# A change to a kernel

A Trainium2 kernel in raw Bass. Each change is traced through the code before it is run; then its result is given, and at the end why.

## The inputs

From the reference program:

~~~python
D_MODEL = 1024
BATCH = 1
SEQ = 512
DEPTH = 2
N_Q_HEADS = 8
N_KV_HEADS = 2
HEAD_DIM = 64
Q_GROUP = N_Q_HEADS // N_KV_HEADS
WINDOW = 128
BLOCK = 128
ROPE_THETA = 500000.0
ROT_DIM = HEAD_DIM // 4
ATTN_WIDTH = N_Q_HEADS * HEAD_DIM
KV_WIDTH = N_KV_HEADS * HEAD_DIM
NEG_INF = -1e30
CONV_WIDTH = D_MODEL // 2
CONV_K = 3
SSM_WIDTH = D_MODEL // 2
SSM_GROUP = 16
SSM_GROUPS = SSM_WIDTH // SSM_GROUP
SSM_STATE = 64
DT_MIN = 1e-3
DT_MAX = 1e-1
N_BRANCH = 3
GATE_WIDTH = N_BRANCH * D_MODEL
FFN_HIDDEN = -(-8 * D_MODEL // (3 * 256)) * 256
NORM_EPS = 1e-6
IN_SIZES = (ATTN_WIDTH, KV_WIDTH, KV_WIDTH, CONV_WIDTH, CONV_WIDTH, CONV_WIDTH, SSM_WIDTH, GATE_WIDTH)
IN_COLS = sum(IN_SIZES)
IN_SPLITS = tuple(int(v) for v in np.cumsum(IN_SIZES)[:-1])
DEPTH_2 = 1
V_DIM = 2 * HEAD_DIM
N_HEADS = D_MODEL // V_DIM
D_QK = 2 * N_HEADS * HEAD_DIM
D_V = N_HEADS * V_DIM
D_CONV = D_MODEL
CONV_WIDTH_2 = 31
D_FF = 4 * D_MODEL
N_BRANCH_2 = 2
N_MOD = 6
Q_BLOCK = 128
def setup_inputs(seed=0):
    out = dict(first_inputs(seed))
    for name, value in second_inputs(seed + 1).items():
        if name != "x":
            out[name + "_2"] = value
    return out
def setup_inputs(seed=0):
    import zlib
    import numpy as np
    out = dict(_drawn_inputs(seed))
    spreads = {}
    factors = {'ssm_a_re': 200.0,
     'lambda_q2_2': 8.0,
     'lambda_k2_2': 8.0,
     'b_gate': 4.754,
     'attn_sinks': 3.469,
     'ssm_a_im': 40.224,
     'ssm_b_re': 55.024,
     'ssm_b_im': 55.296,
     'ssm_c_re': 56.288,
     'ssm_c_im': 55.144,
     'ssm_log_dt': 44.096}
    for name, (base, spread) in spreads.items():
        noise = np.random.default_rng([zlib.crc32(name.encode()), seed]).standard_normal(out[name].shape)
        drawn = base * np.exp(spread * noise) if base else spread * noise
        out[name] = __import__('jax').numpy.asarray(drawn.astype(out[name].dtype))
    for name, factor in factors.items():
        out[name] = (out[name] * factor).astype(out[name].dtype)
    return out
~~~

## The kernel

This version passes the check below. Parts that the changes do not touch are left out, as marked.

~~~python
import concourse.bass as bass
from concourse import mybir
from contextlib import ExitStack, contextmanager
import itertools
import math
F32 = mybir.dt.float32
F32R = mybir.dt.float32r
ALU = mybir.AluOpType
ACT = mybir.ActivationFunctionType
AX = mybir.AxisListType
P = 128
T = 512
NB = T // P
D = 1024
KD = D // P
# ... lines 16 to 18 left out
SLOTS = 4
AHEAD = SLOTS - 1
# ... lines 21 to 68 left out
    def done(self, ins):
        ins.then_inc(self.sem, 1)
        self.k += 1
        self.eng.wait_ge(self.sem, self.base + self.k)
# ... lines 73 to 83 left out
def build(nc, d):
    with ExitStack() as top:
# ... lines 86 to 99 left out
        ones = sb(top, "ones", [P, 2])
        pick = ones[:, 1:2]
# ... lines 102 to 113 left out
        ps = top.enter_context(nc.psum_tensor("ps", [P, 8, T], F32))
# ... lines 115 to 153 left out
        before = [0]
# ... lines 155 to 177 left out
        def multiply_unit(pe, u, outs, rhs, first, last, turn0=0, only=None, ready=None, between=None,
# ... lines 179 to 183 left out
            for o, out in enumerate(outs):
                if only is not None and o != only:
                    continue
# ... lines 187 to 206 left out
        def dve_add_squares(dve, steps, sq, before=0, turn=0):
# ... lines 208 to 212 left out
        def pe_sum(pe, sq, bank, sem_in=None, value=0, n_sq=1):
            if sem_in is not None:
                pe.wait_ge(sem_in, value)
            for n in range(NB):
                for kt in range(n_sq):
                    ins = pe.matmul(ps[:, bank, n:n + 1], sq[:, kt, n * P:(n + 1) * P], ones[:, 0:1],
                                    start=kt == 0, stop=kt == n_sq - 1)
            ins.then_inc(sums_done, 1)
        def dve_mean(dve, bank, turn, c_mean, width=NB, div=D):
# ... lines 222 to 226 left out
        def pe_spread(pe, src, bank, sem_in, turn):
            pe.wait_ge(sem_in, turn + 1)
            for n in range(NB):
                ins = pe.matmul(ps[:, bank, n * P:(n + 1) * P], src[:, n:n + 1].to_broadcast([P, P]), ident[:, :],
# ... lines 231 to 290 left out
        def order1():
# ... lines 292 to 294 left out
            groups += [("gc", 0), ("co", 0), ("gc", 1), ("co", 1), ("kv", 0), ("q", 0), ("q", 1)]
            for p in range(2, 4):
                groups += [("gc", p), ("co", p)]
# ... lines 298 to 346 left out
        c7_free = sem("c7_free")
# ... lines 348 to 390 left out
        row_copied = sem("row_copied")
        y_scaled = sem("y_scaled")
        x_renewed = sem("x_renewed")
        h_scaled = sem("h_scaled")
# ... lines 395 to 410 left out
        ada_step = sem("ada_step")
        ada_used = sem("ada_used")
        ada_full = sem("ada_full")
        ada_parts = sem("ada_parts")
        ada_kept = sem("ada_kept")
        ada_in = [sem(f"ada_in{k}") for k in range(2)]
        squared, mixed, m1_kept, s_made = lag_full, c_powers, b_powers, lags_done
        t_made, t_round, t_rest = bu_half, bu_full, ssm_x
        piece_hi, piece_used, lo_pool, lo_dve = ssm_y, ssm_y_free, arg_done, frac_done
        pair_in = [trig_done, turns_done]
# ... lines 421 to 426 stand in the diff
            parts, part_kept]
        in_ffn = [sem("ffn_" + n) for n in (
            'x_ready', 'row_kept', 'scaled', 'next_hi', 'next_square', 'dve_step', 'squares', 'square_sum',
            'sums_done', 'mean_done', 'rstd_done', 'spread', 'normed', 'h_hi_done', 'h_lo_done', 'x_done',
            'x_done_odd', 'pair_scaled', 'parts', 'part_kept')]
        ffn_sems = [s for s in all_sems if s not in slot_sems and s not in mixer_sems]
        spill = nc.dram_tensor("x_spill", (P, KD * T), F32, kind="Internal").ap()
        def first_of_mixer1(l, n):
            p, i = divmod(n, 2)
# ... lines 436 to 445 left out
        def mixer1(l, loaded, rounded, following):
# ... lines 447 to 449 left out
            with ExitStack() as st:
# ... lines 451 to 498 left out
                def emptied(eng, gi):
                    eng.wait_ge(acc_free[gi % 2], gi // 2 + 1)
                with nc.Block(no_gpsimd_drain=True) as block:
                    @block.sync
                    def _(sp):
# ... lines 504 to 522 left out
                        for gi, (name, p) in enumerate(G1):
# ... lines 524 to 532 left out
                            else:
                                at = {"u": IN_U, "kv": IN_K, "q": IN_Q, "cc": IN_CC, "cx": IN_CX, "cb": IN_CB,
                                      "gc": IN_G + D, "ga": IN_G, "gs": IN_G + 2 * D}[name] + 256 * p
# ... lines 536 to 540 left out
                    def _(pool):
                        fractions_at = {START1[SINES_AT_0 + 1]: 0}
                        fractions_at.update({START1[gi] + AHEAD: ct for gi, ct in ANGLES_AT.items() if ct})
                        for un in range(UNITS1 + AHEAD):
                            if un == SLOTS:
                                pool_rsqrt(pool, 0)
                            if un in fractions_at:
                                pool.wait_ge(arg_done, fractions_at[un] + 1)
                                pool.tensor_tensor(arg, argr, arg, ALU.subtract).then_inc(frac_done, 1)
                            if un >= (rounded if l else 2):
                                rest_unit(pool, un)
                    @block.tensor
                    def _(pe):
                        def rotate(i, src):
                            if i >= 2:
                                pe.wait_ge(c7_free, i - 1)
                            pe.matmul(ps[:, 7 - i % 2, :], rot[:, :], src, start=True, stop=True).then_inc(c7_full, 1)
                        def matrices(ct):
# ... lines 559 to 561 left out
                            for part in range(2):
                                for n in range(STEP - 1):
                                    for j in range(4):
                                        s = 4 * ct + j
                                        pe.matmul(ps[32 * j:32 * j + 32, 6 + part, n * P:(n + 1) * P],
                                                  LAM[STEP - 2 - n][part][:, l, s:s + 1].to_broadcast([P, 32]), ident[:, :],
# ... lines 568 to 640 left out
                        for gi, (name, p) in enumerate(G1):
# ... lines 642 to 644 left out
                            if 0 <= a < 8:
                                if a == 0:
                                    pe.wait_ge(kdup, 32)
                                    pe.wait_ge(c7_free, 6)
                                    pe.wait_ge(ssm_y_free, SSM_TILES)
                                scores(a)
                            if gi >= 2:
                                emptied(pe, gi - 2)
# ... lines 653 to 713 left out
                            if gi == KV_AT + 2:
                                emptied(pe, KV_AT)
# ... lines 716 to 721 left out
                            if KV_AT + 3 <= gi <= KV_AT + 4:
                                p0 = gi - KV_AT - 3
                                emptied(pe, KV_AT + 1 + p0)
# ... lines 725 to 727 left out
                    def _(act):
                        step = Count(act, act_step)
                        ahead = [rounded]
                        def prefetch(n):
                            while ahead[0] < min(n, UNITS1 + AHEAD):
# ... lines 733 to 832 left out
                        for gi, (name, p) in enumerate(G1):
# ... lines 834 to 843 left out
                            prefetch(START1[gi] + 1 + AHEAD)
# ... lines 845 to 852 left out
                            if gi == KV_AT + 4:
                                act.wait_ge(c7_free, 1)
# ... lines 855 to 860 left out
                            if name not in HALF:
                                prefetch(START1[gi] + 2 + AHEAD)
                            src = banks(gi)
                            if name == "mx" and p:
                                if p == 1:
                                    full(act, at1[("so", 3)])
                                emptied(act, gi - 1)
                                act_next(act, range(2 * p - 2, 2 * p), next_gain, b_hi, [a_hi_32[:, 4, :]] + MS, lambda kt: None)
                            if name in ("q", "cc", "kv"):
# ... lines 870 to 874 left out
                                else:
                                    if name == "cc" and p == 1:
                                        emptied(act, at1[("cx", 0)])
                                    act.activation(q[:, two, :] if name == "q" else cc, src, ACT.Copy).then_inc(done, 1)
                            elif name in ("gc", "ga", "gs"):
                                full(act, gi)
                                dst = {"gc": gconv, "ga": ga[:, two, :], "gs": gs[:, two, :]}[name]
                                if name == "gc" and p:
                                    emptied(act, gi - 1)
                                if name == "ga" and p == 0:
                                    act.wait_ge(ssm_x, SSM_TILES)
                                if name == "gs" and p == 0:
                                    act.wait_ge(ssm_y, SSM_TILES)
                                    emptied(act, at1[("co", 3)])
                                    act.wait_ge(ys_done, 4)
                                b = {"ga": 0, "gc": 8, "gs": 16}[name] + 2 * p
# ... lines 891 to 894 left out
                            elif name == "cb":
                                emptied(act, gi)
# ... lines 897 to 907 left out
                    def _(dve):
                        step = Count(dve, dve_step)
                        tt, ts, stt = dve.tensor_tensor, dve.tensor_scalar, dve.scalar_tensor_tensor
                        pd = Count(dve, par_dve)
                        if l == 0:
                            step.done(dve.memset(ones[:, :], 1.0))
# ... lines 914 to 921 left out
                        def turn_angles():
                            step.done(ts(NN, TH, 1.0 / TWO_PI, ROUND, ALU.mult, ALU.add))
                            step.done(ts(NN, NN, ROUND, None, ALU.subtract))
                            for c in (PI_HI, PI_MID, PI_LO):
                                step.done(stt(TH, NN, -c, TH, ALU.mult, ALU.add))
                            step.done(ts(TH, TH, 1.0 / TWO_PI, 0.5, ALU.mult, ALU.min))
                            step.done(ts(TAU, TH, -0.5, None, ALU.max))
                            step.done(ts(TH, TAU, 0.25, None, ALU.add))
                            step.done(ts(NN, TH, ROUND, None, ALU.add))
                            pd.done(stt(PHC, NN, ROUND, TH, ALU.subtract, ALU.subtract))
                            step.done(ts(biases[:, :, 0:24], both_layers("b_gate", 24), 0.5, None, ALU.mult))
                            step.done(ts(TAU4, TAU, 4.0, None, ALU.mult))
                            step.done(ts(TH, TAU4, ROUND, None, ALU.add))
                            step.done(ts(TH, TH, ROUND, None, ALU.subtract))
# ... lines 936 to 953 left out
                        def input_factors():
# ... lines 955 to 961 left out
                            step.done(ts(LR, LAM[0][0], -1.0, None, ALU.add))
# ... lines 963 to 981 left out
                            times([g_powers[:, part, :, :, 1:STEP].rearrange("p l s n -> p n l s") for part in range(2)],
                                  [f.unsqueeze(1).to_broadcast(shape) for f in copies[0:2]],
# ... lines 984 to 1021 left out
                        def scale_u(p):
                            emptied(dve, p)
                            both = u[:, 2 * p:2 * p + 2, :]
                            Count(dve, scaled, p).done(
                                tt(both, both, trig[:, 0, 0:T].unsqueeze(1).to_broadcast([P, 2, T]), ALU.mult))
# ... lines 1027 to 1034 left out
                        def turns(ct):
                            if ct:
                                dve.wait_ge(trig_done, ct)
                            td.done(tt(arg[:, 0:T].rearrange("p (j c) -> p j c", j=4),
                                       trow[:, :].unsqueeze(1).to_broadcast([P, 4, NC]),
                                       TAU4[:, l, 4 * ct:4 * ct + 4].unsqueeze(2).to_broadcast([P, 4, NC]), ALU.mult))
# ... lines 1041 to 1044 left out
                        def c_matrices(ct):
# ... lines 1046 to 1049 left out
                            c_re, c_im = (cT[:, r, ct, :].rearrange("p (j h) -> p j h", j=4).unsqueeze(2).to_broadcast(shape)
                                          for r in range(2))
                            g_re, g_im = (gk[:, r, j, :].unsqueeze(3).to_broadcast(shape) for r in range(2))
# ... lines 1053 to 1061 left out
                        def b_matrices(ct):
                            dve.wait_ge(lag_full, ct + 1)
                            shape = [P, STEP - 1, P]
                            b_re, b_im = (bT[:, r, ct, :].unsqueeze(1).to_broadcast(shape) for r in range(2))
# ... lines 1066 to 1086 left out
                        def states(ct):
# ... lines 1088 to 1092 left out
                            sin2, cos2 = (sines_t[:, f, :, :].unsqueeze(1).to_broadcast(wide) for f in range(2))
# ... lines 1094 to 1098 left out
                            for j in range(4):
                                mag = MAG4[:, l, 4 * ct + j:4 * ct + j + 1].to_broadcast([P, NC])
# ... lines 1101 to 1111 left out
                        def gelu_start(ct):
# ... lines 1113 to 1117 left out
                            step.done(ts(yw, yw, 0.044715, 1.0, ALU.mult, ALU.add))
# ... lines 1119 to 1122 left out
                        c7 = Count(dve, c7_free)
# ... lines 1124 to 1132 left out
                        def softmax(a):
# ... lines 1134 to 1139 left out
                            mask = band[:, lo:].unsqueeze(1).to_broadcast([P, 4, 2 * P - lo])
# ... lines 1141 to 1145 left out
                            step.done(ts(att[:, 1, :], att[:, 0, :], -1.0, None, ALU.mult))
# ... lines 1147 to 1150 left out
                            pr_ready.done(tt(part, part, att[:, 5, :].unsqueeze(2).to_broadcast([P, 4, 2 * P - lo]), ALU.mult))
# ... lines 1152 to 1158 left out
                        def short_conv(p):
                            for i in range(2):
                                w = [pcol("conv_w", 4 * j + 2 * p + i) for j in range(3)]
                                step.done(ts(conv[:, i, :], z[:, i, 0:T], w[0], None, ALU.mult))
# ... lines 1163 to 1165 left out
                        for gi, (name, p) in enumerate(G1):
# ... lines 1167 to 1200 left out
                            if name == "cx":
                                full(dve, gi)
                                emptied(dve, gi - 1)
# ... lines 1204 to 1210 left out
                            elif name == "co":
                                full(dve, gi)
                                emptied(dve, gi - 1)
                                freed(stt(m[:, two, :], gconv, 1.0, src, ALU.add, ALU.mult))
                            elif name in ("ao", "so"):
                                gate = {"ao": ga, "so": gs}[name][:, two, :]
                                full(dve, gi)
                                emptied(dve, at1[({"ao": "ga", "so": "gs"}[name], p)])
# ... lines 1219 to 1226 left out
                            elif name == "gl":
                                emptied(dve, gi)
# ... lines 1229 to 1238 left out
        def ffn1_first(l, loaded, rounded, following):
# ... lines 1240 to 1254 left out
            with ExitStack() as st:
# ... lines 1256 to 1266 left out
                with nc.Block(no_gpsimd_drain=True) as block:
# ... lines 1268 to 1311 left out
                    def _(pool):
# ... lines 1313 to 1319 left out
                        for n in range(last_u - per, total + AHEAD):
                            rest_unit(pool, n)
                    @block.tensor
                    def _(pe):
# ... lines 1324 to 1368 left out
                        for b in range(ADA_BLOCKS):
                            g = slice(32 * (b % 4), 32 * (b % 4) + 32)
                            ins = pe.matmul(ps[g, 4 + b // 4, :], ones[:, 0:1].to_broadcast([P, 32]),
# ... lines 1372 to 1443 left out
                    def _(dve):
                        step = Count(dve, dve_step)
                        tt, ts, stt = dve.tensor_tensor, dve.tensor_scalar, dve.scalar_tensor_tensor
# ... lines 1447 to 1454 left out
                        def add_ada(block):
                            out = ada_sums[:, bass.ds(block * ADA_W, ADA_W)]
                            for kt in range(KD):
# ... lines 1458 to 1460 left out
                                if kt == 0:
                                    ada_steps.done(ts(out, src, w, None, ALU.mult))
# ... lines 1463 to 1489 left out
                        rstd_row = row[:, :].unsqueeze(1).to_broadcast([P, 2, T])
# ... lines 1491 to 1493 left out
                        step.done(ts(c_col[:, 2, :], c_col[:, 1, :], 0.5, None, ALU.mult))
# ... lines 1495 to 1530 left out
        def ffn1_last(l, loaded, rounded, following):
# ... lines 1532 to 1556 left out
            with ExitStack() as st:
# ... lines 1558 to 1577 left out
                with nc.Block(no_gpsimd_drain=True) as block:
# ... lines 1579 to 1627 left out
                    def _(pool):
# ... lines 1629 to 1656 left out
                        for n in range(units, units + AHEAD):
                            rest_unit(pool, n)
                    @block.tensor
                    def _(pe):
# ... lines 1661 to 1766 left out
                        for kt in range(KD):
                            pe.wait_ge(next_square, kt + 1)
                            for n, w in enumerate((ones[:, 0:1], g_squared[:, kt:kt + 1])):
                                strip = 2 * (kt % 2) + n
                                ins = pe.matmul(ps[32 * strip:32 * strip + 32, 0, :], w.to_broadcast([P, 32]), a_hi_32[:, kt, :],
# ... lines 1772 to 1869 left out
                    def _(dve):
                        step = Count(dve, dve_step)
                        tt, ts, stt = dve.tensor_tensor, dve.tensor_scalar, dve.scalar_tensor_tensor
# ... lines 1873 to 1914 left out
                        rstd_row = row[:, :].unsqueeze(1).to_broadcast([P, 2, T])
# ... lines 1916 to 1982 left out
        def ffn2(hid, act_in, sums_w, raw_d, spare):
# ... lines 1984 to 1996 left out
            late = (4, 5, 6, 7, 0, 1, 2, 3)
# ... lines 1998 to 2060 left out
            def gpsimd(pool):
                for n in range(AHEAD, SLOTS):
# ... lines 2063 to 2170 left out
            def scalar(act):
# ... lines 2172 to 2224 left out
                for n, kt in enumerate(late):
# ... lines 2226 to 2232 left out
            def vector(dve):
# ... lines 2234 to 2316 left out
                def add_square(n):
                    dve.wait_ge(squares, n + 1)
                    (Count(dve, square_sum) if n == KD - 2 else step).done(
                        tt(sq[:, 4, :], sq[:, 4, :], sq[:, late[n], :], ALU.add))
# ... lines 2321 to 2335 left out
                row = ps[:, SPREAD_BANK, :].unsqueeze(1).to_broadcast([P, 2, T])
# ... lines 2337 to 2342 left out
        def order2():
# ... lines 2344 to 2346 left out
            for name in ("q", "k", "v", "gc", "ga", "cv", "wo"):
# ... lines 2348 to 2351 left out
        at2 = {g: i for i, g in enumerate(G2)}
        COL2 = {"ua": 0, "ub": D, "q": 2 * D, "k": 3 * D, "v": 4 * D, "gc": 5 * D, "ga": 6 * D}
        CONV_AT = 2
        SIDE_TAPS = 6
        FIRST_SIDE = TAPS - SIDE_TAPS
        TAP_BANK = 5
        FIRST_BANK = 4
        LN_AT = 18
        ITEMS2 = [(h, n) for h in range(HEADS2) for n in range(NB)]
        SUM_UNIT = 1.0 / T
        HALVES = 4
        N_STEPS = len(ITEMS2) + 3
        def halves_from(gi, half, values):
            return {divmod(HALVES * gi + half + n, HALVES): v for n, v in enumerate(values)}
# ... lines 2366 to 2374 stand in the diff
        HEAD_BANK = [4, 6, 4, 6, 5, 7, 4, 6]
        KEEP_AT = {(LN_AT, 1): (0, SUM_BANK), (LN_AT + 1, 3): (1, SUM_BANK), (CV3 - 2, 3): (2, 4), (CV3 - 1, 3): (3, 5)}
        def mixer2(st, loaded, rounded, following):
            h_hi, h_lo = a_hi, a_lo
            q, k, gc = b_hi_32, b_lo_32, c_pair_32
            pr = sb(st, "m_pr", [P, 2, 2, T])
            pt = sb(st, "m_pt", [P, 2, T])
            par = sb(st, "m_par", [P, NP2_COLS])
            small = sb(st, "m_small", [P, 88])
            with ExitStack() as first:
# ... lines 2385 to 2392 left out
            vT = gc
# ... lines 2394 to 2405 left out
            kept, first_row = pt[:, 0, :], pt[:, 1, :]
            y_weighted = k[:, 2, :]
            ON_POOL = (5, 6, 7)
# ... lines 2409 to 2416 left out
            tap_sum, tap_prod = gc[:, 4, :], [gc[:, 5 + m, :] for m in range(3)]
# ... lines 2418 to 2424 left out
            def emptied(eng, gi):
                eng.wait_ge(acc_free[gi % 2], gi // 2 + 1)
            def sync(sp):
# ... lines 2428 to 2439 left out
                for gi in range(len(G2)):
# ... lines 2441 to 2444 left out
                    if gi == at2[("wo", 0)]:
# ... lines 2446 to 2450 left out
            def gpsimd(pool):
                pool_steps, roped = Count(pool, pool_step), Count(pool, rope_done)
                summed = Count(pool, tap_summed)
                for un in range(UNITS2 + AHEAD):
                    if un == 0:
# ... lines 2456 to 2459 left out
                    half = (un - 1) // 2 - CONV_AT
                    if un % 2 == 0 and 0 <= half < 2 * KD:
                        for m in range(3):
                            if half % 2 == 0 and m == 0:
                                if half:
                                    pool.wait_ge(conv_done, half)
                                continue
# ... lines 2467 to 2470 left out
                    if un % 2 == 1 and 11 <= un // 2 <= 18:
                        i = un // 2 - 11
                        dst = (q if i < 4 else k)[:, 2 * (i % 4):2 * (i % 4) + 2, :]
                        emptied(pool, 8 + i)
                        for o in range(2):
                            pool.wait_ge(rope_sin, 2 * i + o + 1)
                            pool_steps.done(pool.tensor_tensor(dst[:, o, :], dst[:, o, :], cos_t, ALU.mult))
                            roped.done(pool.tensor_tensor(dst[:, o, :], dst[:, o, :], pt[:, o, :], ALU.add))
                    if un == 2 * (LN_AT + 3) + 1:
                        pool_rsqrt(pool, 1)
                    if un in (2 * CV3 + 2, 2 * CV3 + 4):
                        r = (un - 2 * CV3 - 2) // 2
                        these = slice(16 * r, 16 * r + 16)
                        pool.wait_ge(mean_done, 3 + r)
                        pool.tensor_tensor(rstd[:, these], rstd[:, these], neg_half[:, these], ALU.pow)\
# ... lines 2486 to 2507 stand in the diff
                pe.wait_ge(picks_made, 1)
                for n in range(NB):
                    ins = pe.matmul(ps[:, SUM_BANK, n:NB + n + 1:NB], a_lo_32[:, 0, n * P:(n + 1) * P], strip_picks,
                                    start=True, stop=True)
                ins.then_inc(sums_done, 1)
                pe_spread(pe, rstd[:, NB:2 * NB], SPREAD_BANK, rstd_done, 0)
                h = [(h_hi[:, i, :], h_lo[:, i, :]) for i in range(KD)]
                def scores(i):
                    hd, n = ITEMS2[i]
# ... lines 2517 to 2552 left out
                def sum_parts(src, tiles, bank):
                    for n, kt in enumerate(tiles):
                        g = slice(32 * (n % 4), 32 * (n % 4) + 32)
                        ins = pe.matmul(ps[g, bank, :], ones[:, 0:1].to_broadcast([P, 32]), src[:, kt, :],
# ... lines 2557 to 2568 left out
                def spread_head(hd):
# ... lines 2570 to 2581 left out
                    for n in range(NB):
                        i = 16 * (hd // 4) + 4 * n + hd % 4
                        ins = pe.matmul(ps[:, bank, n * P:(n + 1) * P],
                                        rstd[:, i:i + 1].to_broadcast([P, P]), ident[:, :], start=True, stop=True)
# ... lines 2586 to 2588 left out
                def wo_sums():
                    one = ones[:, 0:1].to_broadcast([P, 32])
# ... lines 2591 to 2593 left out
                    for t in (6, 7):
# ... lines 2595 to 2601 left out
                        ins = strip(2, gain_post[:, t:t + 1].to_broadcast([P, 32]), ga[:, t, :], False, t == 7)
                    ins.then_inc(parts, 1)
                for gi, (name, p) in enumerate(G2):
                    if gi >= 2:
                        emptied(pe, gi - 2)
                    outs = [banks(gi)[:, 0, :], banks(gi)[:, 1, :]]
                    for half in range(HALVES):
                        if (gi, half) == (LN_AT, 0):
                            pe.wait_ge(conv_done, 16)
                            pe.wait_ge(rope_sin, 16)
                            sum_parts(conv, range(KD), SUM_BANK)
                        if (gi, half) == (LN_AT, 2):
# ... lines 2614 to 2629 stand in the diff
                            slot(s)
                        if (gi, half) == (CV3 - 2, 2):
                            head_parts(0, 4)
                        if (gi, half) == (CV3 - 1, 0):
                            head_columns(0, 6)
                        if (gi, half) == (CV3 - 1, 2):
                            head_parts(1, 5)
                        if (gi, half) == (CV3, 0):
                            head_columns(1, 7)
                        for hd in SPREADS_AT.get((gi, half), []):
# ... lines 2640 to 2649 left out
                    if gi == 0:
                        pe.wait_ge(first_root, 1)
                        for n in range(NB):
                            ins = pe.matmul(ps[:, FIRST_BANK, n * P:(n + 1) * P],
                                            rstd[:, n:n + 1].to_broadcast([P, P]), ident[:, :], start=True, stop=True)
                        ins.then_inc(first_spread, 1)
                    if 9 <= gi <= 16:
                        src = (q if gi < 13 else k)[:, 2 * ((gi - 9) % 4):2 * ((gi - 9) % 4) + 2, :]
                        emptied(pe, gi - 1)
# ... lines 2659 to 2663 left out
                    if 17 <= gi <= 20:
                        w = gi - 17
                        emptied(pe, gi - 1)
# ... lines 2667 to 2682 left out
            def scalar(act):
                step = Count(act, act_step)
                ahead = [rounded]
                def prefetch(n):
                    while ahead[0] < min(n, UNITS2 + AHEAD):
# ... lines 2688 to 2725 left out
                for gi, (name, p) in enumerate(G2):
                    two = slice(2 * p, 2 * p + 2)
                    done = acc_free[gi % 2]
                    def slot(i):
# ... lines 2730 to 2733 left out
                        for kt in PRODUCTS_AT.get((gi, half), []):
                            multiplied(act, 2 * at2[("ga", 3)] + kt // 4)
# ... lines 2736 to 2751 left out
                    if gi == LN_AT + 1:
# ... lines 2753 to 2755 left out
                    for half in range(HALVES):
# ... lines 2757 to 2764 left out
                        if half % 2 == 0:
                            prefetch(2 * gi + 1 + half // 2 + AHEAD)
                        for kt in TANH_AT.get((gi, half), []):
                            act.wait_ge(ln_ready, kt + 1)
                            lt.done(act.activation(ln_tanh[:, kt, :], conv[:, kt, :], ACT.Tanh, scale=0.5))
                        if (gi, half) == (CV3, 3):
                            multiplied(act, 2 * CV3)
                            for kt in range(4):
                                prod_round(h_hi[:, kt, :], gc[:, kt, :], 0.5)
# ... lines 2774 to 2800 left out
                    elif name in ("gc", "ga"):
                        if name == "ga" and p == 0:
                            act.wait_ge(prod_ready, KD)
                        act.activation((gc if name == "gc" else ga)[:, two, :], src, ACT.Tanh, scale=0.5)\
# ... lines 2805 to 2833 left out
                    if gi == CV3:
                        for kt in range(4, KD):
                            prod_round(h_hi[:, kt, :], gc[:, kt, :], 0.5)
                act.wait_ge(parts, 5)
                act.activation(kept, ps[:, SUM_BANK, :], ACT.Copy).then_inc(part_kept, 1)
                round_unit(act, UNITS2 + AHEAD)
                act.wait_ge(y_scaled, 3)
                act.activation(first_row, ps[:, FIRST_ROW, :], ACT.Copy).then_inc(row_copied, 1)
# ... lines 2842 to 2852 left out
            def vector(dve):
                step = Count(dve, dve_step)
                tt, ts, stt = dve.tensor_tensor, dve.tensor_scalar, dve.scalar_tensor_tensor
                Count(dve, picks_made).done(tt(strip_picks, ident[:, 0:P:32][:, 0:2], ident[:, 0:P:32][:, 2:4], ALU.add))
                step.done(dve.tensor_reduce(pick, ident[:, 0:P:32], AX.X, ALU.add))
                step.done(ts(pick, pick, 1.0 / D, None, ALU.mult))
# ... lines 2859 to 2863 left out
                step.done(ts(rstd[:, 0:2 * NB], ps[:, SUM_BANK, 0:2 * NB], 1.0 / D, None, ALU.mult))
                step.done(ts(first, first, EPS, None, ALU.add))
# ... lines 2866 to 2885 left out
                step.done(ts(head_gain, pcol("head_norm"), 1.0 - LAM_INIT, None, ALU.mult))
                dve.wait_ge(par_act, 1)
                step.done(tt(neg_lam, lam_t[:, 3:4], lam_t[:, 2:3], ALU.subtract))
                step.done(ts(neg_lam, neg_lam, LAM_INIT, None, ALU.subtract))
                Count(dve, half_w_done).done(ts(half_w, taps_w[:, KD * FIRST_SIDE:KD * TAPS], 0.5, None, ALU.mult))
# ... lines 2891 to 2900 left out
                def taps(half):
# ... lines 2902 to 2904 left out
                    for j in range(first, last):
                        w = taps_w[:, KD * j + kt:KD * j + kt + 1]
                        src = u[:, kt, j:j + T]
                        if j == 0:
                            step.done(ts(acc, src, w, None, ALU.mult))
# ... lines 2910 to 2917 left out
                def maxima(i):
# ... lines 2919 to 2923 left out
                    mask = band[:, P:2 * P].unsqueeze(1).to_broadcast([P, 2, P])
# ... lines 2925 to 2936 left out
                pready = Count(dve, prod_ready)
# ... lines 2938 to 2946 left out
                def head_means(r, bank):
# ... lines 2948 to 2951 left out
                    step.done(ts(limit, squared, SUM_UNIT ** 2 * 2.0 ** 120, None, ALU.mult))
                    step.done(ts(floor, squared, SUM_UNIT ** 2 * EPS, None, ALU.mult))
                    dve.wait_ge(sums_done, 3 + r)
                    step.done(tt(in_range[:, these], src, limit, ALU.is_lt))
                    step.done(ts(rstd[:, these], src, 2.0 ** 120, 256.0 / VD, ALU.min, ALU.mult))
                    cm.done(tt(rstd[:, these], rstd[:, these], floor, ALU.add))
                def head_roots(r):
                    these = slice(16 * r, 16 * r + 16)
                    dve.wait_ge(rstd_done, 3 + r)
                    Count(dve, rstd_kept, r).done(tt(rstd[:, these], rstd[:, these], in_range[:, these], ALU.mult))
                def head_normed(hd):
                    dve.wait_ge(spread, 3 + hd + 1)
                    hdn.done(stt(ga[:, hd, :], ga[:, hd, :], head_gain, ps[:, HEAD_BANK[hd], :], ALU.mult, ALU.mult))
# ... lines 2965 to 2977 stand in the diff
                            emptied(dve, gi)
                        else:
                            step.done(ins)
                for gi, (name, p) in enumerate(G2):
                    two = slice(2 * p, 2 * p + 2)
                    src = banks(gi)
                    if CONV_AT <= gi < CONV_AT + 16:
                        taps(gi - CONV_AT)
                    if gi == LN_AT:
                        dve.wait_ge(spread, 2)
                        for kt in range(KD):
                            ct.done(tt(conv[:, kt, :], conv[:, kt, :], ps[:, SPREAD_BANK, :], ALU.subtract))
                    if gi == LN_AT + 2:
# ... lines 2991 to 2998 left out
                    for half in range(HALVES):
# ... lines 3000 to 3004 left out
                        for kt in CENTRED_AT.get((gi, half), []):
                            step.done(stt(conv[:, kt, :], conv[:, kt, :], pcol("conv_ln_g", kt),
                                          ps[:, SUM_BANK, :], ALU.mult, ALU.mult))
                            lr.done(ts(conv[:, kt, :], conv[:, kt, :], pcol("conv_ln_b", kt), None, ALU.add))
                        for kt in GATED_AT.get((gi, half), []):
                            dve.wait_ge(ln_th, kt + 1)
                            pready.done(stt(conv[:, kt, :], ln_tanh[:, kt, :], 1.0, conv[:, kt, :], ALU.add, ALU.mult))
# ... lines 3012 to 3021 left out
                        for hd in SPREADS_AT.get((gi, half), []):
                            if hd == 4:
                                for kt in range(4):
                                    prod_rest(kt, gc[:, kt, :])
                            head_normed(hd)
                            if hd < 6:
                                pready.done(tt(gc[:, hd, :], gc[:, hd, :], ga[:, hd, :], ALU.add))
                        for hd in HEADS_AT.get((gi, half), []):
                            if hd == 0:
                                dve.wait_ge(prod_lo, KD)
                                emptied(dve, at2[("ga", 2)])
                                emptied(dve, at2[("ga", 3)])
                            dve.wait_ge(o_hi, NB * (hd + 1))
                            ts(conv[:, hd, :], att[:, hd, :], 2.0 ** 64, -2.0 ** 64, ALU.min, ALU.max)\
# ... lines 3036 to 3039 left out
                    if name == "ub":
                        emptied(dve, gi - 1)
                        emptied(dve, gi)
# ... lines 3043 to 3045 left out
                    if name == "wo":
                        if p == 0:
# ... lines 3048 to 3051 left out
                            step.done(ts(picks[:, 0:2], picks[:, 0:2], 1.0 / D, None, ALU.mult))
                            step.done(ts(picks[:, 2:3], ident[:, 64:65], 2.0 / D, None, ALU.mult))
# ... lines 3054 to 3061 left out
                            xy.done(tt(ga[:, 2 * p + o, :], q[:, 2 * p + o, :], src[:, o, :], ALU.mult))
                        for t in range(2 * p, 2 * p + 2) if p < 3 else ():
                            dve.wait_ge(squares, 2 * KD + t + 1)
                            g, gg = gain_post[:, t:t + 1], weights[:, t, 1:2]
                            if t == 0:
                                step.done(ts(y_weighted, conv[:, t, :], gg, None, ALU.mult))
                                step.done(ts(ga[:, t, :], ga[:, t, :], g, None, ALU.mult))
                                continue
                            step.done(stt(y_weighted, conv[:, t, :], gg, y_weighted, ALU.mult, ALU.add))
# ... lines 3071 to 3078 stand in the diff
                dve.wait_ge(sums_done, 5)
                cm.done(ts(first, means[:, 0, :], EPS, None, ALU.add))
                dve.wait_ge(rstd_done, 5)
                step.done(tt(part, means[:, 1, :], first, ALU.mult))
                step.done(tt(part, means[:, 2, :], part, ALU.add))
                step.done(tt(part, part, first, ALU.mult))
                step.done(tt(part, part, x_squares, ALU.add))
                cm.done(ts(second, part, 0.0, EPS, ALU.max, ALU.add))
                ys, hs, hm = Count(dve, y_scaled), Count(dve, h_scaled), Count(dve, h_made)
                def shifted(kt):
                    ys.done(tt(x[:, kt, :], x[:, kt, :], ps[:, FIRST_ROW, :], ALU.mult))
                def renormed(kt):
                    dve.wait_ge(x_renewed, kt + 1)
                    if kt >= 4:
                        dve.wait_ge(h_kept, kt - 3)
                    hs.done(stt(scaled_in[kt % 4], x[:, kt, :], ffn_gains[:, kt:kt + 1], ps[:, SECOND_ROW, :],
                                ALU.mult, ALU.mult))
                def rest_made(kt):
                    dve.wait_ge(h_rounded, kt + 1)
                    hm.done(stt(b_lo[:, kt, :], scaled_in[kt % 4], mod[:, 24 + kt:25 + kt], b_hi[:, kt, :].bitcast(F32),
                                ALU.add, ALU.subtract))
                emptied(dve, len(G2) - 2)
                emptied(dve, len(G2) - 1)
# ... lines 3102 to 3110 stand in the diff
                    if kt + 1 < KD:
                        renormed(kt + 1)
                    rest_made(kt)
            return (sync, gpsimd, tensor, scalar, vector), (hid, act_in, sums_w, raw_d, pr)
        units_f1 = 4 + 6 * (CHUNKS1 - 1) + 2
        for l in range(DEPTH):
            stage[0] = f"{l}_"
            mixer1(l, SLOTS, AHEAD if l else 0, lambda n: first_of_ffn1(l, n))
            before[0] += UNITS1
            (
# ... lines 3121 to 3123 left out
            if l + 1 < DEPTH:
                ffn1_first(l, SLOTS, AHEAD, lambda n: first_of_mixer1(l + 1, n))
                before[0] += units_f1
            else:
                before[0] += ffn1_last(l, SLOTS, AHEAD, first_of_mixer2)
# ... lines 3129 to 3143 left out
        with ExitStack() as st:
            mixer, room = mixer2(st, SLOTS, AHEAD, first_of_ffn2)
# ... lines 3146 to 3181 left out
def _consts():
# ... lines 3183 to 3193 left out
    for n, rot, theta in ((1, HD // 4, 500000.0), (2, HD, 10000.0)):
        half = rot // 2
        inv = (np.float32(theta) ** (-np.arange(0, rot, 2, dtype=np.float32) / np.float32(rot))).astype(np.float32)
        ang = (pos[None, :] * inv[:, None]).astype(np.float32).astype(np.float64)
        cos, sin = np.ones((P, T)), np.zeros((P, T))
# ... lines 3199 to 3240 left out
        np.broadcast_to(lambdas, (P, 256))], axis=1)
# ... lines 3242 to 3265 left out
~~~

## The check

Each version is built for the chip and then run in the instruction-level simulator with its race detector on. The run must end, and the outputs must be finite and agree with the reference within bounds. A version can fail by a data race, a semaphore race, a deadlock, NaN or inf, wrong values, a read of memory that it has not written, or a refusal by the build. The simulator fills memory that was never written with NaN and refuses most reads of bytes that still belong to an earlier tile.

## Change 1, to the kernel above

~~~diff
--- before.py
+++ after.py
@@ -421,6 +421,7 @@
         d_in = [gelu_in, gelu_th]
         h_kept, lo_down = kdup, lo_dve
         gains_squared, strips, picks_made = mod_read, ada_kept, s_exp
+        gate_raised = c7_free
         in_mixer = [
             x_ready, row_kept, scaled, next_hi, next_square, dve_step, squares, square_sum, sums_done,
             mean_done, rstd_done, spread, normed, h_hi_done, h_lo_done, x_done, x_done_odd, pair_scaled,
@@ -2366,9 +2367,9 @@
         STEPS_AT = {at: [i] for at, i in halves_from(LN_AT + 3, 1, range(N_STEPS)).items()}
         HEADS_AT = halves_from(at2[("cv", 0)], 2, [(0, ), (1, ), (2, 3), (), (4, ), (5, 6), (7, )])
         CV_TAKEN_AT = {(at2[("cv", p + 1)], 1): at2[("cv", p)] for p in range(2)}
-        CENTRED_AT = halves_from(LN_AT + 2, 3, [range(n, n + 2) for n in range(0, KD, 2)])
-        TANH_AT = halves_from(LN_AT + 3, 1, [range(n, n + 2) for n in range(0, KD, 2)])
-        GATED_AT = halves_from(LN_AT + 4, 0, [range(n, n + 2) for n in range(0, KD, 2)])
+        CENTRED_AT = halves_from(LN_AT + 2, 1, [range(n, n + 2) for n in range(0, KD, 2)])
+        TANH_AT = halves_from(LN_AT + 2, 2, [range(n, n + 2) for n in range(0, KD, 2)])
+        GATED_AT = halves_from(LN_AT + 2, 3, [range(n, n + 2) for n in range(0, KD, 2)])
         PRODUCTS_AT = halves_from(at2[("ga", 3)], 2, [range(n, n + 2) for n in range(0, KD, 2)])
         CV3 = at2[("cv", 3)]
         SPREADS_AT = {(CV3 - 1, 3): range(0, 2), (CV3, 0): range(2, 4), (CV3, 3): range(4, 8)}
@@ -2486,22 +2487,22 @@
                             .then_inc(rstd_done, 1)
                     if un >= rounded:
                         rest_unit(pool, un)
+                    t = un - 2 * at2[("ga", 0)] - AHEAD
+                    if 0 <= t < KD:
+                        emptied(pool, at2[("gc", t // 2)])
+                        pool.tensor_tensor(gc[:, t, :], gc[:, t, :], ones[:, 0:1].to_broadcast([P, T]), ALU.add)\
+                            .then_inc(gate_raised, 1)
                 for n in range(2):
                     root = rstd[:, NB * n:NB * n + NB]
                     pool.wait_ge(mean_done, 5 + n)
                     pool.tensor_tensor(root, root, neg_half[:, 0:NB], ALU.pow).then_inc(rstd_done, 1)
                 pool.wait_ge(x_back, 16)
                 for kt in range(KD):
-                    if kt in (0, 1, 2):
-                        late = ON_POOL[kt]
-                        if kt == 0:
-                            pool.wait_ge(y_scaled, 1)
-                            pool.tensor_tensor(x[:, 0, :], x[:, 0, :], q[:, 0, :], ALU.add).then_inc(x_renewed, 1)
+                    if kt in ON_POOL:
+                        if kt == ON_POOL[0]:
                             pool.wait_ge(row_copied, 1)
-                        pool_steps.done(pool.tensor_tensor(x[:, late, :], x[:, late, :], first_row, ALU.mult))
-                        if kt == 0:
-                            continue
-                    if kt < ON_POOL[0]:
+                        pool_steps.done(pool.tensor_tensor(x[:, kt, :], x[:, kt, :], first_row, ALU.mult))
+                    else:
                         pool.wait_ge(y_scaled, kt + 1)
                     pool.tensor_tensor(x[:, kt, :], x[:, kt, :], q[:, kt, :], ALU.add).then_inc(x_renewed, 1)
             def tensor(pe):
@@ -2614,16 +2615,16 @@
                             pe.wait_ge(part_kept, 1)
                             pe.matmul(ps[:, SPREAD_BANK, :], pick.to_broadcast([P, P]), of_parts[0], start=True, stop=True)\
                                 .then_inc(spread, 1)
-                        if (gi, half) == (LN_AT + 1, 3):
+                        if (gi, half) == (LN_AT + 1, 2):
                             pe.wait_ge(squares, KD)
                             sum_parts(sq, range(KD), SUM_BANK)
-                        if (gi, half) == (LN_AT + 2, 1):
+                        if (gi, half) == (LN_AT + 2, 0):
                             pe.wait_ge(part_kept, 2)
                             for n in range(NB):
                                 ins = pe.matmul(ps[:, SUM_BANK, n:n + 1], of_parts[1][:, n * P:(n + 1) * P], pick,
                                                 start=True, stop=True)
                             ins.then_inc(sums_done, 1)
-                        if (gi, half) == (LN_AT + 2, 3):
+                        if (gi, half) == (LN_AT + 2, 1):
                             pe_spread(pe, rstd, SUM_BANK, rstd_done, 1)
                         i, o = half // 2, half % 2
                         for s in STEPS_AT.get((gi, half), []):
@@ -2965,13 +2966,13 @@
                 def cv_taken(gi):
                     p, src = G2[gi][1], banks(gi)
                     full(dve, gi)
-                    emptied(dve, at2[("gc", p)])
+                    dve.wait_ge(gate_raised, 2 * p + 2)
                     for o in range(2):
                         t = 2 * p + o
                         if gi == CV3 and o:
+                            pready.done(tt(gc[:, 6, :], gc[:, 6, :], ga[:, 6, :], ALU.add))
                             for kt in (4, 5):
                                 prod_rest(kt, gc[:, kt, :])
-                        step.done(ts(gc[:, t, :], gc[:, t, :], 1.0, None, ALU.add))
                         ins = stt(gc[:, t, :], src[:, o, :], pcol("conv_b_out", t), gc[:, t, :], ALU.add, ALU.mult)
                         if o:
                             ins.then_inc(acc_free[gi % 2], 1)
@@ -3071,8 +3072,8 @@
                             step.done(stt(ga[:, 0, :], ga[:, t, :], g, ga[:, 0, :], ALU.mult, ALU.add))
                             (added if t == 5 else step).done(tt(conv[:, 0, :], conv[:, 0, :], conv[:, t, :], ALU.add))
                     if gi == CV3:
+                        pready.done(tt(gc[:, 7, :], gc[:, 7, :], ga[:, 7, :], ALU.add))
                         for hd in (6, 7):
-                            pready.done(tt(gc[:, hd, :], gc[:, hd, :], ga[:, hd, :], ALU.add))
                             prod_rest(hd, gc[:, hd, :])
                 means = ps[:, MEANS_BANK, 0:3 * NB].rearrange("p (n m) -> p m n", m=3)
                 first, second, part = (rstd[:, NB * n:NB * n + NB] for n in range(3))
@@ -3102,9 +3103,9 @@
                 dve.wait_ge(spread, 12)
                 for kt in range(3):
                     shifted(kt)
-                dve.wait_ge(row_copied, 1)
                 dve.wait_ge(spread, 13)
                 renormed(0)
+                dve.wait_ge(row_copied, 1)
                 for kt in range(KD):
                     if kt + 3 < ON_POOL[0]:
                         shifted(kt + 3)
~~~

### Trace

1. The diff, in order.
 - `gate_raised = c7_free`: a second name for a mixer1 semaphore.
 - `CENTRED_AT`, `TANH_AT`, `GATED_AT`: earlier slots for DVE on `conv`, Act on `ln_tanh`, DVE on `conv`; SUM_BANK is read.
 - Pool: `gc[:, t, :] + 1` with `ones[:, 0:1]`, increment `gate_raised`.
 - Pool tail: `x` tiles in plain order; `y_scaled`, `row_copied`, `x_renewed`.
 - PE: the three layer norm steps on SUM_BANK move one or two halves earlier.
 - `cv_taken`: waits `gate_raised`, loses its own +1, and takes the add of head 6.
 - `gi == CV3`: head 7 is added, then both rests.
 - DVE tail: `renormed(0)` goes before the `row_copied` wait.

2. Group numbers. Pool's `emptied(pool, 8 + i)` for q then k gives q 8..11, k 12..15. Following `order2`, v is 16..19, gc 20..23, ga 24..27, cv 28..31, wo 32..35. LN_AT is 18, CV3 is 31.

3. New timetable. `halves_from(20, 1, ...)` gives centred pairs at (20,1), (20,2), (20,3), (21,0). Tanh pairs sit at (20,2), (20,3), (21,0), (21,1). Gated pairs sit at (20,3), (21,0), (21,1), (21,2). PE sums squares at (19,2), makes columns at (20,0), spreads at (20,1).

4. Is SUM_BANK free at (19,2)? Its earlier contents were parts 0, kept by Act at (18,1), and PE waited `part_kept, 1` before the first mean spread. `KEEP_AT` still copies parts 1 at (19,3), after the sum. At (20,0) PE waits `part_kept, 2` before overwriting. At (20,1) `pe_spread` waits `rstd_done` 2, which Pool gives after `mean_done`, so DVE has read the columns. No two engines meet in that bank along these lines.

5. Does the earlier wait for `rstd_done` close a cycle? Pool runs `pool_rsqrt(pool, 1)` at un = 2 * 21 + 1 = 43, before `rest_unit(43)` and after `rest_unit(42)`. Act reaches unit 42 by `prefetch(2 * 19 + 1 + 1 + 3) = prefetch(43)` at (19,2). Slot 42 % 4 = 2 was unit 38, which PE finishes in (19,0) and (19,1). PE then stands at (20,1) waiting for Pool, and Pool needs nothing from unit 40 onwards. Act's `prefetch(45)` at (20,2) wants unit 40 finished; PE finishes it once Pool's root arrives. Pool's root needs DVE's mean at gi 20, fed by PE at (20,0), fed by Act's copy at (19,3). Each arrow points backwards in program order; no cycle.

6. `squares`: PE waits KD at (19,2). Lines 2753 to 2755, at `gi == LN_AT + 1`, are left out, but they lie before Act's half loop of gi 19, and PE's old wait at (19,3) was met by the same producer. Nothing printed makes that producer wait for half 2 of group 19.

7. Chain of tanh and gating. DVE (20,1) gives `ln_ready` 2; Act (20,2) needs 1 and 2. DVE (20,3) centres 4 and 5 first, then waits `ln_th` 1 and 2 from Act (20,2). Middle trip: Act (21,0) needs `ln_ready` 6, given by the centring at DVE (20,3), which precedes the gating there. Last: Act (21,1) needs 8 from DVE (21,0), where gating waits `ln_th` 4 from Act (20,3). DVE (21,2) gates on `ln_th` 8 from Act (21,1). Act must also finish the tanh of group 20 before (21,0); PE finishes group 20 without DVE's later work. It closes.

8. Where does DVE wait for the spread before reading SUM_BANK? The lines 2991 to 2998 and 3000 to 3004 are left out. A wait inside the block `if gi == LN_AT + 2` would serve the new slot; a wait tied to half 3 would not. This stays unsettled, and no printed line shows a fault. The memory behind `ln_tanh`, written from (20,2), is also defined out of view; `ga` waits `prod_ready, KD`, which still follows the last gated read.

9. Pool's raise. t = un - 48 - 3, so un 51..58. At un 51 Pool has passed `rest_unit(51)`, which Act feeds at gi 24 (`prefetch(52)`). It waits `emptied(20)`, acc_free[0] >= 11, incremented by Act's tanh of gc. For t = 7, un 58, it waits `emptied(23)`, acc_free[1] >= 12. These groups have passed; no stall ahead of units that PE needs. Could another increment meet the wait? Group 22 is only filled after `emptied(pe, 20)`, so the counts are ordered.

10. Operand legality: SBUF only, all fp32, `ones[:, 0:1]` with a zero step. The Trainium skill's PSUM page bars GpSimd from PSUM; none here. `ones` column 0 is set by `dve.memset(ones[:, :], 1.0)` and `pick` rewrites only column 1. Each raise touches a different tile, so no raise depends on another.

11. `gate_raised`: the eight increments come from Pool alone. DVE waits 2, 4, 6, 8 for p 0..3. DVE's first `stt` on gc tiles 2p and 2p+1 follows both raises, and the raise follows Act's tanh, so dropping `emptied(dve, gc)` loses nothing. Does `c7_free` start at zero? mixer1 counts it from the start in both layers (`pe.wait_ge(c7_free, i - 1)`), so it is cleared between them; the other mixer1 semaphores reused in mixer2, such as `kdup` as `h_kept`, need the same before mixer2. The clearing lines are out of view. No printed line of mixer2 uses `c7_free` under its own name.

12. Head 6 and 7 adds. SPREADS_AT (31,3) normalises heads 4..7 and adds 4 and 5: `prod_ready` 8 + 6 = 14. In `cv_taken(31)`, o = 0 writes gc 6 and ends with `step.done(ins)`, so the add at o = 1 reads finished data, count 15. `prod_rest` 4 and 5 need Act's rounds, which need 13 and 14. Then gc 7 is written, `emptied(dve, gi)` waits for it, and the add gives 16. Tile order 6, 7 is kept, so Act's rounding sees the same numbers. The rest of 6 now comes after the add of 7, harmless.

13. Pool tail. kt 0..4 wait `y_scaled` kt + 1; kt 5 waits `row_copied` once, then scales under `pool_steps.done` before adding; 6 and 7 likewise. `x_renewed` still rises 1..8 in tile order.

14. DVE tail. Three shifts give `y_scaled` 3, Act copies FIRST_ROW. `renormed(0)` waits `spread, 13` and `x_renewed, 1`, and reads SECOND_ROW. Does this collide with Act's read? Two banks are named, written by spreads 12 and 13 while shifts on the first are still running, so they are separate. `shifted(3)`, the next FIRST_ROW read, comes after the `row_copied` wait. Pool's tile 0 add needs only `y_scaled` 1, so no cycle. `scaled_in[0]` has no printed reader that `row_copied` alone ordered.

15. Weighing. Cycles, counts and bank sharing close wherever the lines are printed. The riskiest new access is DVE's SUM_BANK read at (20,1); PE's side closes by `pe_spread(pe, rstd, SUM_BANK, rstd_done, 1)`, while DVE's spread wait is out of view. The second risk is the raise of gc, closed by `dve.wait_ge(gate_raised, 2 * p + 2)`. The forecast is a pass, with the unseen wait and the unseen place of `ln_tanh` as the remaining doubt.

Verdict before the run: it passes the check (chance of passing: 82 in 100).

### Result

The version passed the check.

## Why change 1 passed

A near version failed with a data race:

~~~text
PsumBankConflict: PSUM bank conflict (core 0): DVE READ(ps) and the earlier Activation READ(ps) both use PSUM bank 6, partitions 0-31, and nothing orders them: the earlier instruction is Activation instruction #1118 and engine DVE is only synchronized with Activation instructions through #1116.
Prior Instruction I-21106 : ACT Activation wait:S[y_scaled]>=3 out=[dt.float32@sb_m_pt_set+512:[[1024, 128], [1, 512]]] in=[dt.float32@ps_set+3072:[[4096, 128], [1, 512]], 0, 1, 0] func=ActivationFunctionType.Copy  update:S[row_copied]++1
[cut]
~~~

From that version to this one:

~~~diff
--- before.py
+++ after.py
@@ -3106,4 +3106,5 @@
                 dve.wait_ge(spread, 13)
                 renormed(0)
+                dve.wait_ge(row_copied, 1)
                 for kt in range(KD):
                     if kt + 3 < ON_POOL[0]:
~~~

The place where the near version broke is DVE's tail. DVE issues `shifted(0)` to `shifted(2)` on FIRST_ROW, and Act then waits for `y_scaled` 3 and copies that same row of `ps` into `first_row`. The next DVE read of the row is `shifted(3)`, first in the `kt` loop. `dve.wait_ge(row_copied, 1)` stands between `renormed(0)` and that loop, so Act's copy ends first. `renormed(0)` may precede the wait because it reads SECOND_ROW.

The near version had no such wait at that place, and the one added line is the whole difference. Its message names Act's copy: wait `y_scaled>=3`, update `row_copied`, input `ps_set+3072`. 3072 / 512 is 6, so FIRST_ROW is bank 6. The cut message does not show the DVE instruction; it is likely `shifted(3)`, because shifts 0 to 2 are ordered before the copy by `y_scaled`.

The deciding rule is in the message (two engines in one PSUM bank and partitions with nothing ordering them) and in the Trainium skill's PSUM page, which says that ScalarE and VectorE reads of one bank and quadrant collide even when both only read, with an error and wrong data. The near version on a chip was not run.

The trace in hindsight. The forecast was right. Step 14 decided it: "`shifted(3)`, the next FIRST_ROW read, comes after the `row_copied` wait", the very order that the near version lacked. Recounted: Pool's root at un 43, raises at un 51 to 58, `prod_ready` 14, 15, 16.

Step 15 ranked the SUM_BANK read and the gc raise above this wait, though the near version failed at the wait. Steps 6, 8 and 11 lean on left-out lines: the producer of `squares` (6), DVE's spread wait and the home of `ln_tanh` (8), and the clearing of `c7_free` (11). Step 14 inferred that the two rows lie in different banks. The pass settles these for the simulator.

To carry over. When a wait is moved past some PSUM reads in order to start another engine's work sooner, list each later read of the bank that the other engine is copying, and check that the wait still stands before the first of them, even if both sides only read.
